# A change to a kernel

A Trainium2 kernel in raw Bass. Each change is traced through the code before it is run; then its result is given, and at the end why.

## The inputs

From the reference program:

~~~python
D_MODEL = 1024
BATCH = 1
SEQ = 512
DEPTH = 1
D_MIX = D_MODEL
MOBA_HEADS = 8
MOBA_HEAD_DIM = 64
D_MOBA = MOBA_HEADS * MOBA_HEAD_DIM
GMLP_GROUPS = 8
GMLP_GROUP_DIM = 64
D_GMLP = GMLP_GROUPS * GMLP_GROUP_DIM
D_IN_PROJ = 3 * D_MOBA + 2 * D_GMLP
MOBA_BLOCK = 256
MOBA_TOPK = 3
Q_CHUNK = 128
GMLP_CHUNK = 128
NUM_BUCKETS = 32
REL_MAX_DISTANCE = 128
D_FF = -(-(8 * D_MODEL) // (3 * 256)) * 256
EPS = 1e-6
NEG = -1e9
kernel_name = 'hybrid_moba_chunked_gmlp_block'
_drawn_inputs = setup_inputs
def setup_inputs(seed: int = 0) -> dict:
    key = jax.random.key(seed)
    ks = jax.random.split(key, 16)
    def nrm(k, shape, scale):
        return jax.random.normal(k, shape, jnp.float32) * scale
    return {
        'x': nrm(ks[0], (BATCH, SEQ, D_MODEL), 1.0),
        'rel_bias': nrm(ks[1], (NUM_BUCKETS, MOBA_HEADS), 0.3),
        'norm_mix': 1.0 + nrm(ks[2], (DEPTH, D_MODEL), 0.05),
        'w_in': nrm(ks[3], (DEPTH, D_MODEL, D_IN_PROJ), D_MODEL ** -0.5),
        'gmlp_ln_g': 1.0 + nrm(ks[4], (DEPTH, D_GMLP), 0.05),
        'gmlp_ln_b': nrm(ks[5], (DEPTH, D_GMLP), 0.02),
        'w_spatial': nrm(ks[6], (DEPTH, GMLP_GROUPS, GMLP_CHUNK, GMLP_CHUNK), GMLP_CHUNK ** -0.5),
        'b_spatial': 1.0 + nrm(ks[7], (DEPTH, GMLP_GROUPS, GMLP_CHUNK), 0.1),
        'out_norm_b': 1.0 + nrm(ks[8], (DEPTH, D_MOBA), 0.05),
        'out_norm_a': 1.0 + nrm(ks[9], (DEPTH, D_GMLP), 0.05),
        'w_out': nrm(ks[10], (DEPTH, D_MIX, D_MODEL), D_MIX ** -0.5),
        'norm_ffn': 1.0 + nrm(ks[11], (DEPTH, D_MODEL), 0.05),
        'w_gate': nrm(ks[12], (DEPTH, D_MODEL, D_FF), D_MODEL ** -0.5),
        'w_up': nrm(ks[13], (DEPTH, D_MODEL, D_FF), D_MODEL ** -0.5),
        'w_down': nrm(ks[14], (DEPTH, D_FF, D_MODEL), D_FF ** -0.5),
        'norm_final': 1.0 + nrm(ks[15], (D_MODEL,), 0.05),
    }
def setup_inputs(seed=0):
    import zlib
    import numpy as np
    out = dict(_drawn_inputs(seed))
    spreads = {}
    factors = {'gmlp_ln_g': 3.917, 'gmlp_ln_b': 21.745}
    for name, (base, spread) in spreads.items():
        noise = np.random.default_rng([zlib.crc32(name.encode()), seed]).standard_normal(out[name].shape)
        drawn = base * np.exp(spread * noise) if base else spread * noise
        out[name] = __import__('jax').numpy.asarray(drawn.astype(out[name].dtype))
    for name, factor in factors.items():
        out[name] = (out[name] * factor).astype(out[name].dtype)
    return out
~~~

## The kernel

This version passes the check below. Parts that the changes do not touch are left out, as marked.

~~~python
from contextlib import ExitStack
import numpy as np
import concourse.bass as bass
from concourse import mybir
P = 128
D = 1024
SEQ = 512
HEADS = 8
HD = 64
GROUPS = 8
GD = 64
HALF = 512
# ... lines 13 to 15 left out
EPS = 1e-6
NEG = -1e9
TT = SEQ // P
KT = D // P
RING = 4
CHUNK = 256
# ... lines 22 to 29 stand in the diff
ALU = mybir.AluOpType
ACT = mybir.ActivationFunctionType
GROUP_COL = [3 * HALF + HALF, 3 * HALF, 0, HALF, 2 * HALF]
# ... lines 33 to 35 left out
PT_AT = [0, 512, 896, 1152]
PT_Q0 = [0, 128, 256, 256]
PT_ALL = 1408
# ... lines 39 to 45 left out
def hybrid_layer(nc, x, rel_bias, norm_mix, w_in, gmlp_ln_g, gmlp_ln_b, w_spatial, b_spatial, out_norm_b,
                 out_norm_a, w_out, norm_ffn, w_gate, w_up, w_down, norm_final, out):
    with ExitStack() as ctx:
        def sb(name, shape, dt=F32):
            return ctx.enter_context(nc.sbuf_tensor(name, shape, dt))
        def sem(name):
            return ctx.enter_context(nc.semaphore(name))
        ps = ctx.enter_context(nc.psum_tensor("ps", [P, 8, HALF], F32))
        rel_dram = nc.dram_tensor("rel_by_distance", (HEADS, REL), F32, kind="Internal")
        xres = sb("xres", [P, TT, D])
        h_hi = sb("h_hi", [P, KT, SEQ], F32R)
        h_lo = sb("h_lo", [P, KT, SEQ], F32R)
        w_raw = sb("w_raw", [P, RING, 1024])
        w_hi = sb("w_hi", [P, RING, 1024], F32R)
        w_lo = sb("w_lo", [P, RING, 1024], F32R)
        gain = sb("gain", [P, D])
        q_hi = sb("q_hi", [P, 4, SEQ], F32R)
        q_lo = sb("q_lo", [P, 4, SEQ], F32R)
        k_hi = sb("k_hi", [P, 4, SEQ], F32R)
        k_lo = sb("k_lo", [P, 4, SEQ], F32R)
        v_hi = sb("v_hi", [P, TT, HALF], F32R)
        v_lo = sb("v_lo", [P, TT, HALF], F32R)
        ya_hi = sb("ya_hi", [P, 4, SEQ], F32R)
        ya_lo = sb("ya_lo", [P, 4, SEQ], F32R)
# ... lines 70 to 73 left out
        ident = sb("ident", [P, P])
        ones = sb("ones", [P, 2])
        small = sb("small", [P, 160])
        flat = bias[:, :, :].rearrange("p h s -> p (h s)")
        u_act = flat[:, 0:2048].rearrange("p (t c) -> p t c", t=TT)
        z_act = flat[:, 2048:4096].rearrange("p (t c) -> p t c", t=TT)
        wsp_raw = flat[:, 0:1024].rearrange("p (g s) -> p g s", g=GROUPS)
# ... lines 81 to 86 stand in the diff
        prob = work[:, :].rearrange("p (b n) -> p b n", b=2)
        silu = work[:, 0:2 * HALF].rearrange("p (f n) -> p f n", f=2)
        prod = work[:, 2 * HALF:4 * HALF].rearrange("p (f n) -> p f n", f=2)
        zn_hi, zn_lo = v_hi, v_lo
        wt_hi = ya_hi[:, 0:2, :].rearrange("p a (g t) -> p (a g) t", t=P)
        wt_lo = ya_lo[:, 0:2, :].rearrange("p a (g t) -> p (a g) t", t=P)
        pt_hi = h_hi[:, :, :].rearrange("p k s -> p (k s)")
        pt_lo = h_lo[:, :, :].rearrange("p k s -> p (k s)")
# ... lines 95 to 100 stand in the diff
        ss_a, ms_a, rs_a = small[:, 12:16], small[:, 16:20], small[:, 20:24]
        ms_b, rs_b = small[:, 24:28], small[:, 28:32]
        ms_z, rs_z = small[:, 32:36], small[:, 36:40]
        mv_z = small[:, 40:48].rearrange("p (t c) -> p t c", c=2)
        st_z = small[:, 48:72].rearrange("p (t c) -> p t c", c=6)
        half = small[:, 72:76]
        top = small[:, 76:84].rearrange("p (b t) -> p b t", b=2)
        neg_top = small[:, 84:92].rearrange("p (b t) -> p b t", b=2)
        total = small[:, 92:100].rearrange("p (b t) -> p b t", b=2)
        inv = small[:, 100:108].rearrange("p (b t) -> p b t", b=2)
# ... lines 111 to 117 stand in the diff
        ffn_landed = sem("ffn_landed")
        final_landed = sem("final_landed")
# ... lines 120 to 124 left out
        lnb_landed = sem("lnb_landed")
        na_landed = sem("na_landed")
# ... lines 127 to 132 stand in the diff
        const_step = sem("const_step")
        const_ready = sem("const_ready")
        rel_ready = sem("rel_ready")
        wsp_masked = sem("wsp_masked")
        ss_ready = sem("ss_ready")
        ms_ready = sem("ms_ready")
        rs_ready = sem("rs_ready")
        hn_ready = sem("hn_ready")
        hn_turned = sem("hn_turned")
        h_hi_ready = sem("h_hi_ready")
        h_lo_ready = sem("h_lo_ready")
# ... lines 144 to 161 left out
        v_lo_ready = sem("v_lo_ready")
# ... lines 163 to 170 left out
        ya_lo_ready = sem("ya_lo_ready")
        pt_zeroed = sem("pt_zeroed")
        scores_done = sem("scores_done")
        logits_ready = sem("logits_ready")
# ... lines 175 to 185 left out
        yb_lo_ready = sem("yb_lo_ready")
# ... lines 187 to 189 left out
        tile_done = sem("tile_done")
        x_added = sem("x_added")
        gu_done = sem("gu_done")
        silu_ready = sem("silu_ready")
# ... lines 194 to 199 stand in the diff
            return v.partition_broadcast(P)
        def w_unit(buf, i):
            return buf[:, i % RING, :]
        def pair(buf, i):
            return w_unit(buf, i).rearrange("p (k n) -> p k n", k=2)
        def quad(buf, i):
            return w_unit(buf, i).rearrange("p (k n) -> p k n", k=4)
        def rows_of(w, r, n, k):
# ... lines 208 to 223 stand in the diff
            sp.dma_start(xres[:, 3, :], x[3 * P:4 * P, :]).then_inc(x_landed[3], 16)
            for i in range(1, RING):
                load_in(i)
            sp.dma_start(wsp_raw, w_spatial.rearrange("g t s -> t g s")).then_inc(wsp_landed, 16)
            for i in range(RING, NIN):
                load_in(i)
# ... lines 230 to 245 stand in the diff
                              .then_inc(w_landed[(LOOP0 + i) % RING], 16)
                        else:
                            r = (it * 2 + cc) * CHUNK + (j - 4) * P
                            sp.dma_start(w_unit(w_raw, LOOP0 + i), w_down[bass.ds(r, P), :])\
                              .then_inc(w_landed[(LOOP0 + i) % RING], 16)
            last = LOOP0 + 6 * (CHUNKS - 1)
# ... lines 252 to 261 stand in the diff
            pool.memset(half, -0.5).then_inc(const_step, 1)
            pool.memset(ones[:, :], 1.0).then_inc(const_step, 1)
# ... lines 264 to 266 left out
            def power(ss, ms, rs, ready, n, ms_sem, rs_sem, at, width):
                pool.wait_ge(ready, n)
                pool.tensor_scalar(ms, ss, 1.0 / width, EPS, ALU.mult, ALU.add).then_inc(ms_sem, 1)
                pool.wait_ge(ms_sem, at)
                pool.tensor_tensor(rs, ms, half[:, 0:rs.shape[1]], ALU.pow).then_inc(rs_sem, 1)
# ... lines 272 to 277 stand in the diff
            pool.wait_ge(hn_turned, TT)
            pool.dma_start(ln_g, row(gmlp_ln_g)).then_inc(lng_landed, 16)
            pool.dma_start(ln_b, row(gmlp_ln_b)).then_inc(lnb_landed, 16)
# ... lines 281 to 297 left out
            pool.wait_ge(rel_stored, 16)
            for f in range(HEADS // 2):
# ... lines 300 to 305 stand in the diff
                pool.tensor_tensor(sq_sum, sq_sum, sq_new, ALU.add).then_inc(yb_sq_added, 1)
            pool.wait_ge(yb_ms, 1)
            pool.tensor_tensor(rs_b, ms_b, half, ALU.pow).then_inc(yb_rs, 1)
            pool.wait_ge(yb_ss, 1)
            pool.dma_start(gain[:, :], row(norm_ffn)).then_inc(ffn_landed, 16)
            for t in range(TT):
                power(ss_2[:, t:t + 1], ms_2[:, t:t + 1], rs_2[:, t:t + 1], ss_ready, TT + t + 1, ms_ready,
                      rs_ready, TT + t + 1, D)
# ... lines 314 to 324 stand in the diff
            act.dma_start(norm_b, out_norm_b.rearrange("(f p) -> p f", p=P),
                          allow_slow_non_contiguous=True).then_inc(nb_landed, 16)
            def split_hi(i):
                act.wait_ge(w_landed[i % RING], 16 * (i // RING + 1))
                if i >= RING:
                    act.wait_ge(w_used, i - RING + 1)
                act.activation(w_unit(w_hi, i), w_unit(w_raw, i), ACT.Copy).then_inc(w_hi_ready, 1)
            def square_x(t):
                act.wait_ge(x_landed[t], 16)
                act.activation(ps[:, 2 * t:2 * t + 2, :], xres[:, t, :].rearrange("p (b n) -> p b n", b=2),
                               ACT.Square, accum_out=ss_x[:, t:t + 1]).then_inc(ss_ready, 1)
            def h_evac(t, n, bank):
                act.wait_ge(hn_turned, n)
# ... lines 338 to 347 stand in the diff
            split_hi(1)
            h_evac(2, 3, 4)
# ... lines 350 to 355 left out
            for e in range(1, NIN):
# ... lines 357 to 383 left out
                if e == 17:
                    act.wait_ge(ya_raw, GROUPS)
                    for c in range(TT):
                        act.activation(u_act[:, c, :], z_act[:, c, :], ACT.Square,
                                       accum_out=ss_a[:, c:c + 1]).then_inc(ya_ss, 1)
                if e == 19:
# ... lines 390 to 398 stand in the diff
                if h >= 2:
                    act.wait_ge(pv_done, h - 1)
# ... lines 401 to 403 left out
                at = b * PT_ALL + PT_AT[kt] + kt * P - PT_Q0[kt]
# ... lines 405 to 416 left out
            for s in range(HEADS + 2):
# ... lines 418 to 420 left out
                if s < HEADS:
                    b = s % 2
                    act.wait_ge(top_ready, s + 1)
                    for t in range(TT):
                        p_t = prob[:, b, P_AT[t]:P_AT[t] + (t + 1) * P]
                        act.activation(p_t, p_t, ACT.Exp, bias=neg_top[:, b, t:t + 1],
                                       accum_out=total[:, b, t:t + 1]).then_inc(exp_done, 1)
# ... lines 428 to 456 stand in the diff
                def split_c(j):
                    i = LOOP0 + 6 * cc + j
                    if it is None:
                        split_hi(i)
                        return
                    act.wait_ge(w_landed[i % RING], (it * 3 + (i // RING + 1)) * 16)
# ... lines 463 to 474 stand in the diff
                for f in range(2):
                    act.wait_ge(prod_ready, c * 2 + (f + 1))
# ... lines 477 to 490 stand in the diff
                dve.wait_ge(w_hi_ready, i + 1)
                dve.tensor_tensor(w_unit(w_lo, i), w_unit(w_raw, i), w_unit(w_hi, i).bitcast(F32),
                                  ALU.subtract).then_inc(w_lo_ready, 1)
# ... lines 494 to 501 stand in the diff
                                  ps[:, bank:bank + 2, :].rearrange("p b (k s) -> p (b k) s", s=P),
# ... lines 503 to 521 stand in the diff
                dve.tensor_tensor(zn_lo[:, t, :], z_act[:, t, :], zn_hi[:, t, :].bitcast(F32),
                                  ALU.subtract).then_inc(zn_lo_ready, 1)
# ... lines 524 to 537 left out
            for e in range(1, NIN):
# ... lines 539 to 571 left out
                if e == 18:
                    dve.wait_ge(na_landed, 16)
                    dve.wait_ge(ya_rs, 1)
                    for c in range(TT):
                        dve.scalar_tensor_tensor(out=z_act[:, c, :], in0=z_act[:, c, :], scalar=rs_a[:, c:c + 1],
                                                 in1=norm_a, op0=ALU.mult, op1=ALU.mult).then_inc(ya_scaled, 1)
                if e == 19:
                    for f in range(4):
# ... lines 580 to 595 stand in the diff
                    dve.tensor_tensor(dst, ps[:, 3, :], dst, ALU.add).then_inc(x_added, 1)
# ... lines 597 to 604 stand in the diff
                at = (h % 2) * PT_ALL + PT_AT[kt] + kt * P - PT_Q0[kt]
                dve.wait_ge(pt_hi_ready, 4 * h + kt + 1)
                dve.tensor_tensor(pt_lo[:, at:at + n], ps[:, kt % 2, kt * P:SEQ], pt_hi[:, at:at + n].bitcast(F32),
                                  ALU.subtract).then_inc(pt_lo_ready, 1)
            for s in range(HEADS + 2):
# ... lines 610 to 629 left out
                if s < HEADS:
# ... lines 631 to 633 left out
                    dve.wait_ge(inv_ready, s + 1)
# ... lines 635 to 645 stand in the diff
                    dve.scalar_tensor_tensor(out=yb_lo[r:r + HD, f, :], in0=ps[r:r + HD, 2, :],
# ... lines 647 to 670 stand in the diff
                    if it is None:
                        split_lo(i)
                        return
                    dve.wait_ge(w_hi_ready, unit_wait(it, 6 * cc + j))
# ... lines 675 to 699 stand in the diff
                dst = xres[:, t, n * HALF:(n + 1) * HALF]
                dve.wait_ge(tile_done, c * 8 + (17 + j))
                dve.wait_ge(x_added, c * 8 + (9 + j))
                dve.tensor_tensor(dst, ps[:, 4 + j % 4, :], dst, ALU.add).then_inc(x_added, 1)
            ffn(0, None, -1)
            with dve.Fori(0, (CHUNKS - 1) // 2) as it:
# ... lines 706 to 717 stand in the diff
                (a_hi, a_lo), (b_hi, b_lo) = a, b
                sa, sbb = at
                first = pe.matmul(dst, a_hi[sa], b_hi[sbb], start=start, stop=False)
                if frees:
                    first.then_inc(w_used, 1)
                pe.matmul(dst, a_hi[sa], b_lo[sbb], start=False, stop=False)
                return pe.matmul(dst, a_lo[sa], b_hi[sbb], start=False, stop=stop)
            H, W = (h_hi, h_lo), (w_hi, w_lo)
# ... lines 726 to 740 stand in the diff
                if i == 4:
# ... lines 742 to 744 left out
                if i == 12:
# ... lines 746 to 753 stand in the diff
                        for kk in range(2):
                            last = mm3(ps[:, bank + m, :], w2(i), H,
# ... lines 756 to 782 left out
                if i == 18:
                    pe.wait_ge(ya_scaled, 4)
                    for f in range(4):
                        for c in range(TT):
# ... lines 787 to 834 stand in the diff
                pe.wait_ge(pt_lo_ready, 4 * h + 4)
                if h == 0:
                    pe.wait_ge(pt_zeroed, 4)
                else:
                    pe.wait_ge(yb_lo_ready, h)
                for kt in range(TT):
                    at = b * PT_ALL + PT_AT[kt]
                    n = SEQ - PT_Q0[kt]
                    last = mm3(ps[:, 2, PT_Q0[kt]:SEQ], (v_hi, v_lo), (pt_hi, pt_lo),
# ... lines 844 to 896 stand in the diff
                for j in range(8):
                    t, n = j // 2, j % 2
                    pe.wait_ge(x_added, c * 8 + (13 + j))
                    for f in range(2):
                        i = units + f
                        last = mm3(ps[:, 4 + j % 4, :], (act_hi, act_lo), (w_unit(w_hi, i), w_unit(w_lo, i)),
                                   ((everything, 2 * par + f, slice(t * P, (t + 1) * P)),
                                    (everything, slice(n * HALF, (n + 1) * HALF))), f == 0, f == 1, j + f == 0)
                        if j == 7 and f == 0:
                            last.then_inc(w_used, 1)
                    last.then_inc(tile_done, 1)
            with pe.Fori(0, (CHUNKS - 1) // 2) as it:
# ... lines 909 to 922 stand in the diff
    import numpy as _np
# ... lines 924 to 939 left out
~~~

## The check

Each version is built for the chip and then run in the instruction-level simulator with its race detector on. The run must end, and the outputs must be finite and agree with the reference within bounds. A version can fail by a data race, a semaphore race, a deadlock, NaN or inf, wrong values, a read of memory that it has not written, or a refusal by the build. The simulator fills memory that was never written with NaN and refuses most reads of bytes that still belong to an earlier tile.

## Change 1, to the kernel above

~~~diff
--- before.py
+++ after.py
@@ -22,8 +22,9 @@
 CHUNKS = D_FF // CHUNK
 NIN = 20
 NOUT = 8
-G0 = NIN + NOUT
-LOOP0 = G0 + 4
+LOOP0 = NIN + NOUT
+BY_POOL = 2
+BANK0 = [7, 4, 5, 6]
 REL = SEQ + P - 1
 F32 = mybir.dt.float32
 F32R = mybir.dt.float32r
@@ -81,6 +82,7 @@
         rel_row = flat[0:HEADS, 3072:3072 + REL]
         rel_tab = flat[0:HEADS, 3072 + REL:3072 + REL + BUCKETS]
         hn = work[:, 0:2 * D].rearrange("p (b d) -> p b d", b=2)
+        hn_more = flat[:, 1024:3072].rearrange("p (b d) -> p b d", b=2)
         ln_g = work[:, 0:HALF]
         ln_b = work[:, HALF:2 * HALF]
         norm_a = work[:, 2 * HALF:3 * HALF]
@@ -95,6 +97,9 @@
         sq_new = gain[:, 0:HALF]
         sq_sum = gain[:, HALF:2 * HALF]
         act_hi, act_lo = q_hi, q_lo
+        side_raw = [flat[:, 1024 * i:1024 * (i + 1)] for i in range(4)]
+        side_hi = [b[:, 2 * i:2 * i + 2, :].rearrange("p a n -> p (a n)") for b in (k_hi, ya_hi) for i in range(2)]
+        side_lo = [b[:, 2 * i:2 * i + 2, :].rearrange("p a n -> p (a n)") for b in (k_lo, ya_lo) for i in range(2)]
         ss_x = small[:, 0:4]
         ms_x = small[:, 4:8]
         rs_x = small[:, 8:12]
@@ -111,7 +116,9 @@
         b_sp = small[:, 108:116]
         norm_b = small[:, 116:120]
         ss_2, ms_2, rs_2 = small[:, 120:124], small[:, 124:128], small[:, 128:132]
-        ss_3, ms_3, rs_3 = small[:, 132:136], small[:, 136:140], small[:, 140:144]
+        ss_3 = small[:, 132:140].rearrange("p (t n) -> p t n", n=2)
+        ms_3 = small[:, 140:148].rearrange("p (t n) -> p t n", n=2)
+        rs_3 = small[:, 148:152]
         x_landed = [sem(f"x_landed{t}") for t in range(TT)]
         w_landed = [sem(f"w_landed{s}") for s in range(RING)]
         mix_landed = sem("mix_landed")
@@ -127,6 +134,11 @@
         rel_stored = sem("rel_stored")
         bias_landed = [sem(f"bias_landed{f}") for f in range(HEADS // 2)]
         out_landed = sem("out_landed")
+        side_landed = [sem(f"side_landed{i}") for i in range(4)]
+        side_hi_ready = sem("side_hi_ready")
+        gate_lo_ready = sem("gate_lo_ready")
+        up_lo_ready = sem("up_lo_ready")
+        first_lo_ready = sem("first_lo_ready")
         w_hi_ready = sem("w_hi_ready")
         w_lo_ready = sem("w_lo_ready")
         w_used = sem("w_used")
@@ -194,6 +206,9 @@
         prod_ready = sem("prod_ready")
         a_hi_ready = sem("a_hi_ready")
         a_lo_ready = sem("a_lo_ready")
+        half_ready = sem("half_ready")
+        half_mean = sem("half_mean")
+        last_rs_ready = sem("last_rs_ready")
         fin_ready = sem("fin_ready")
         block = ctx.enter_context(nc.Block())
         def row(v):
@@ -208,16 +223,28 @@
             return w[r:r + k * P, n].rearrange("(k p) n -> p k n", p=P)
         def unit_wait(it, j):
             return it * 12 + (LOOP0 + j + 1)
+        def wait_split(eng, i):
+            if i < BY_POOL:
+                eng.wait_ge(first_lo_ready, i + 1)
+            else:
+                eng.wait_ge(w_lo_ready, i + 1 - BY_POOL)
+        def out_place(j):
+            return divmod(j, 4) if j < 8 else ((j - 8) % 2, (j - 8) // 2)
+        def out_bank(j):
+            return 3 if j < 8 else [4, 5, 6, 7, 3, 4, 5, 6][j - 8]
+        def proj_row(i):
+            return hn[:, i, :] if i < 2 else hn_more[:, i - 2, :]
         @block.sync
         def _(sp):
             def load(i, src, dst=None):
                 if i >= RING:
-                    sp.wait_ge(w_lo_ready, i - RING + 1)
+                    wait_split(sp, i - RING)
                 sp.dma_start(pair(w_raw, i) if dst is None else dst, src).then_inc(w_landed[i % RING], 16)
             def load_in(i):
                 n = GROUP_COL[i // 4]
                 load(i, rows_of(w_in, (i % 4) * 2 * P, slice(n, n + HALF), 2))
             sp.dma_start(xres[:, 0, :], x[0:P, :]).then_inc(x_landed[0], 16)
+            sp.dma_start(gain[:, :], row(norm_mix)).then_inc(mix_landed, 16)
             sp.dma_start(xres[:, 1, :], x[P:2 * P, :]).then_inc(x_landed[1], 16)
             load_in(0)
             sp.dma_start(xres[:, 2, :], x[2 * P:3 * P, :]).then_inc(x_landed[2], 16)
@@ -230,16 +257,17 @@
             for i in range(NOUT):
                 r, n = OUT_AT[i]
                 load(NIN + i, rows_of(w_out, r, slice(n, n + HALF), 2))
-            for j in range(2):
-                load(G0 + j, rows_of(w_gate, j * 4 * P, slice(0, CHUNK), 4), quad(w_raw, G0 + j))
-            for j in range(2):
-                load(G0 + 2 + j, rows_of(w_up, j * 4 * P, slice(0, CHUNK), 4), quad(w_raw, G0 + 2 + j))
+            for i in range(4):
+                sp.wait_ge(logits_ready, 8 * i + 8)
+                sp.dma_start(side_raw[i].rearrange("p (k n) -> p k n", k=4),
+                             rows_of(w_gate if i < 2 else w_up, (i % 2) * 4 * P, slice(0, CHUNK), 4))\
+                  .then_inc(side_landed[i], 16)
             with sp.Fori(0, (CHUNKS - 1) // 2) as it:
                 for cc in range(2):
                     cols = bass.ds((it * 2 + 1 + cc) * CHUNK, CHUNK)
                     for j in range(6):
                         i = 6 * cc + j
-                        sp.wait_ge(w_lo_ready, unit_wait(it, i - RING))
+                        sp.wait_ge(w_lo_ready, unit_wait(it, i - RING - BY_POOL))
                         if j < 4:
                             w = w_gate if j < 2 else w_up
                             sp.dma_start(quad(w_raw, LOOP0 + i), rows_of(w, (j % 2) * 4 * P, cols, 4))\
@@ -252,10 +280,11 @@
             for j in range(2):
                 r = (CHUNKS - 1) * CHUNK + j * P
                 load(last + j, w_down[r:r + P, :], w_unit(w_raw, last + j))
-            for t in range(TT):
-                sp.wait_ge(fin_ready, t + 1)
-                sp.dma_start(out[t * P:(t + 1) * P, :], xres[:, t, :]).then_inc(out_landed, 16)
-            sp.wait_ge(out_landed, 16 * TT)
+            for j in range(2 * TT):
+                t, n = j // 2, slice(j % 2 * HALF, (j % 2 + 1) * HALF)
+                sp.wait_ge(fin_ready, j + 1)
+                sp.dma_start(out[t * P:(t + 1) * P, n], xres[:, t, n]).then_inc(out_landed, 16)
+            sp.wait_ge(out_landed, 16 * 2 * TT)
         @block.gpsimd
         def _(pool):
             pool.memset(ident[:, :], 0.0).then_inc(const_step, 1)
@@ -272,6 +301,11 @@
             for t in range(TT):
                 power(ss_x[:, t:t + 1], ms_x[:, t:t + 1], rs_x[:, t:t + 1], ss_ready, t + 1, ms_ready, rs_ready,
                       t + 1, D)
+                if t >= TT - BY_POOL:
+                    i = t - (TT - BY_POOL)
+                    pool.wait_ge(w_hi_ready, i + 1)
+                    pool.tensor_tensor(w_unit(w_lo, i), w_unit(w_raw, i), w_unit(w_hi, i).bitcast(F32),
+                                       ALU.subtract).then_inc(first_lo_ready, 1)
             pool.wait_ge(wsp_landed, 16)
             pool.affine_select(out=wsp_raw, in_=wsp_raw, compare_op=ALU.is_ge, fill=0.0, base=0,
                                pattern=[[0, GROUPS], [-1, P]], channel_multiplier=1).then_inc(wsp_masked, 1)
@@ -300,6 +334,11 @@
                 src = bass.AP(rel_dram, 2 * f * REL, [[1, P], [REL, 2], [1, SEQ]])
                 pool.dma_start(bias[:, 2 * f:2 * f + 2, :], src).then_inc(bias_landed[f], 16)
             for f in range(1, 4):
+                if f == 3:
+                    for i in range(2):
+                        pool.wait_ge(side_hi_ready, i + 1)
+                        pool.tensor_tensor(side_lo[i], side_raw[i], side_hi[i].bitcast(F32), ALU.subtract)\
+                            .then_inc(gate_lo_ready, 1)
                 pool.wait_ge(yb_sq, 2 * f + 2)
                 if f > 1:
                     pool.wait_ge(yb_sq_added, f - 1)
@@ -314,11 +353,18 @@
             pool.wait_ge(hn_ready, 2 * TT)
             pool.dma_start(gain[:, :], row(norm_final)).then_inc(final_landed, 16)
             for t in range(TT):
-                power(ss_3[:, t:t + 1], ms_3[:, t:t + 1], rs_3[:, t:t + 1], ss_ready, 2 * TT + t + 1, ms_ready,
-                      rs_ready, 2 * TT + t + 1, D)
+                pool.wait_ge(half_ready, 2 * t + 1)
+                pool.tensor_scalar(ms_3[:, t, 0:1], ss_3[:, t, 0:1], 1.0 / D, EPS, ALU.mult, ALU.add)\
+                    .then_inc(half_mean, 1)
+                pool.wait_ge(half_mean, 2 * t + 1)
+                pool.wait_ge(half_ready, 2 * t + 2)
+                pool.tensor_scalar(ms_3[:, t, 1:2], ss_3[:, t, 1:2], 1.0 / D, ms_3[:, t, 0:1], ALU.mult, ALU.add)\
+                    .then_inc(half_mean, 1)
+                pool.wait_ge(half_mean, 2 * t + 2)
+                pool.tensor_tensor(rs_3[:, t:t + 1], ms_3[:, t, 1:2], half[:, 0:1], ALU.pow)\
+                    .then_inc(last_rs_ready, 1)
         @block.scalar
         def _(act):
-            act.dma_start(gain[:, :], row(norm_mix)).then_inc(mix_landed, 16)
             act.dma_start(rel_tab, rel_bias.rearrange("b h -> h b"),
                           allow_slow_non_contiguous=True).then_inc(rel_landed, 16)
             act.dma_start(b_sp, b_spatial.rearrange("g t -> t g"), allow_slow_non_contiguous=True).then_inc(bsp_landed, 16)
@@ -338,10 +384,11 @@
                 act.activation(h_hi[:, :, t * P:(t + 1) * P],
                                ps[:, bank:bank + 2, :].rearrange("p b (k s) -> p (b k) s", s=P),
                                ACT.Copy).then_inc(h_hi_ready, 1)
+            act.preload_act_table(ACT.Gelu_apprx_tanh)
             square_x(0)
             square_x(1)
+            h_evac(0, 1, 0)
             split_hi(0)
-            h_evac(0, 1, 0)
             square_x(2)
             h_evac(1, 2, 2)
             square_x(3)
@@ -390,9 +437,18 @@
                     for f in range(4):
                         act.wait_ge(ya_turned, f + 1)
                         act.activation(ya_hi[:, f, :], ps[:, 4 + f, :], ACT.Copy).then_inc(ya_hi_ready, 1)
-            for t in range(TT):
+            def v_evac(t):
                 act.wait_ge(proj_done, 16 + t + 1)
                 act.activation(v_hi[:, t, :], ps[:, t, :], ACT.Copy).then_inc(v_hi_ready, 1)
+            v_evac(0)
+            v_evac(1)
+            def side_split(i):
+                act.wait_ge(side_landed[i], 16)
+                if i < 2:
+                    act.wait_ge(scores_done, 16 * (i + 1))
+                else:
+                    act.wait_ge(tile_done, 8)
+                act.activation(side_hi[i], side_raw[i], ACT.Copy).then_inc(side_hi_ready, 1)
             def turned_hi(h, kt):
                 b = h % 2
                 act.wait_ge(p_turned, 4 * h + kt + 1)
@@ -428,29 +484,36 @@
                 if 0 <= s - 1 < HEADS:
                     turned_hi(s - 1, 2)
                     turned_hi(s - 1, 3)
-                if s == 4:
+                if s == 0:
+                    v_evac(2)
+                    v_evac(3)
+                if s == 3:
                     split_hi(23)
+                if s == 5:
+                    split_hi(24)
                 if s == 6:
-                    split_hi(24)
                     split_hi(25)
+                if s == 7:
+                    side_split(0)
+                if s == 8:
+                    split_hi(26)
+                    split_hi(27)
                 if s >= 2:
                     yb_evac(s - 2)
-            split_hi(26)
-            split_hi(27)
-            def square_rows(t, n, added, ss):
-                act.wait_ge(x_added, added)
-                if t >= 2 and n < 2 * TT:
-                    act.wait_ge(hn_turned, n - 1)
-                elif t >= 2:
-                    act.wait_ge(ss_ready, n - 1)
-                act.activation(hn[:, t % 2, :], xres[:, t, :], ACT.Square,
-                               accum_out=ss[:, t:t + 1]).then_inc(ss_ready, 1)
-            split_hi(G0)
-            split_hi(G0 + 1)
+                if s == 8:
+                    side_split(1)
+            side_split(2)
+            side_split(3)
             for t in range(TT):
                 if t >= 2:
                     h_evac(t - 2, TT + t - 1, 2 * (t % 2))
-                square_rows(t, TT + t, 8 + 4 + t + 1, ss_2)
+                act.wait_ge(x_added, 8 + 2 * t + 2)
+                if t >= 2:
+                    act.wait_ge(hn_turned, TT + t - 1)
+                act.activation(hn[:, t % 2, :], xres[:, t, :], ACT.Square,
+                               accum_out=ss_2[:, t:t + 1]).then_inc(ss_ready, 1)
+            split_hi(LOOP0)
+            split_hi(LOOP0 + 1)
             h_evac(2, TT + 3, 0)
             h_evac(3, TT + 4, 2)
             def ffn(c, it, cc):
@@ -463,12 +526,13 @@
                     act.wait_ge(w_used, unit_wait(it, 6 * cc + j - RING))
                     act.activation(w_unit(w_hi, i), w_unit(w_raw, i), ACT.Copy).then_inc(w_hi_ready, 1)
                 par = (1 + cc) % 2
-                bank = 4 if it is None else 0
-                split_c(2 if it is not None else 4)
-                split_c(3 if it is not None else 5)
+                banks = BANK0 if it is None else range(4)
+                if it is not None:
+                    split_c(2)
+                    split_c(3)
                 for f in range(2):
                     act.wait_ge(gu_done, c * 4 + (f + 1))
-                    act.activation(silu[:, f, :], ps[:, bank + f, :], ACT.Silu).then_inc(silu_ready, 1)
+                    act.activation(silu[:, f, :], ps[:, banks[f], :], ACT.Silu).then_inc(silu_ready, 1)
                 if it is not None:
                     split_c(4)
                     split_c(5)
@@ -477,14 +541,20 @@
                     if it is not None:
                         act.wait_ge(tile_done, (c - 1) * 8 + 16)
                     act.activation(act_hi[:, 2 * par + f, :], prod[:, f, :], ACT.Copy).then_inc(a_hi_ready, 1)
-                split_c(6)
-                split_c(7)
+                if it is not None:
+                    split_c(6)
+                    split_c(7)
             ffn(0, None, -1)
             with act.Fori(0, (CHUNKS - 1) // 2) as it:
                 for cc in range(2):
                     ffn(it * 2 + (1 + cc), it, cc)
-            for t in range(TT):
-                square_rows(t, 2 * TT + t, 16 + 8 * (CHUNKS - 1) + 2 * t + 2, ss_3)
+            for j in range(2 * TT):
+                t, n = j // 2, slice(j % 2 * HALF, (j % 2 + 1) * HALF)
+                act.wait_ge(x_added, 16 + 8 * (CHUNKS - 1) + j + 1)
+                if j >= 4:
+                    act.wait_ge(half_ready, j - 3)
+                act.activation(hn[:, t % 2, n], xres[:, t, n], ACT.Square,
+                               accum_out=ss_3[:, t, j % 2:j % 2 + 1]).then_inc(half_ready, 1)
         @block.vector
         def _(dve):
             def split_lo(i):
@@ -494,8 +564,7 @@
             def norm_rows(t, n, rs, dst):
                 dve.wait_ge(rs_ready, n + 1)
                 dve.scalar_tensor_tensor(out=dst, in0=xres[:, t, :], scalar=rs[:, t:t + 1], in1=gain[:, :],
-                                         op0=ALU.mult, op1=ALU.mult)\
-                   .then_inc(hn_ready if n < 2 * TT else fin_ready, 1)
+                                         op0=ALU.mult, op1=ALU.mult).then_inc(hn_ready, 1)
             def h_evac(t, n, bank):
                 dve.wait_ge(h_hi_ready, n)
                 dve.tensor_tensor(h_lo[:, :, t * P:(t + 1) * P],
@@ -503,19 +572,15 @@
                                   h_hi[:, :, t * P:(t + 1) * P].bitcast(F32), ALU.subtract)\
                    .then_inc(h_lo_ready, 1)
             dve.wait_ge(mix_landed, 16)
-            norm_rows(0, 0, rs_x, hn[:, 0, :])
-            norm_rows(1, 1, rs_x, hn[:, 1, :])
-            split_lo(0)
+            norm_rows(0, 0, rs_x, proj_row(0))
+            norm_rows(1, 1, rs_x, proj_row(1))
             h_evac(0, 1, 0)
-            dve.wait_ge(hn_turned, 1)
-            norm_rows(2, 2, rs_x, hn[:, 0, :])
+            norm_rows(2, 2, rs_x, proj_row(2))
             h_evac(1, 2, 2)
-            dve.wait_ge(hn_turned, 2)
-            norm_rows(3, 3, rs_x, hn[:, 1, :])
-            split_lo(1)
+            norm_rows(3, 3, rs_x, proj_row(3))
             h_evac(2, 3, 4)
+            h_evac(3, 4, 6)
             split_lo(2)
-            h_evac(3, 4, 6)
             split_lo(3)
             def zn_split(t):
                 dve.wait_ge(zn_hi_ready, t + 1)
@@ -580,16 +645,14 @@
                         dve.wait_ge(ya_hi_ready, f + 1)
                         dve.tensor_tensor(ya_lo[:, f, :], ps[:, 4 + f, :], ya_hi[:, f, :].bitcast(F32),
                                           ALU.subtract).then_inc(ya_lo_ready, 1)
-            for t in range(TT):
+            def v_evac(t):
                 dve.wait_ge(v_hi_ready, t + 1)
                 dve.tensor_tensor(v_lo[:, t, :], ps[:, t, :], v_hi[:, t, :].bitcast(F32),
                                   ALU.subtract).then_inc(v_lo_ready, 1)
-            for b in range(2):
-                for buf in (pt_hi, pt_lo):
-                    at = b * PT_ALL + PT_AT[3]
-                    dve.memset(buf[:, at:at + P].bitcast(F32), 0.0).then_inc(pt_zeroed, 1)
+            v_evac(0)
+            v_evac(1)
             def add_tile(j):
-                n, t = j % 8 // 4, j % 4
+                n, t = out_place(j)
                 dve.wait_ge(tile_done, j + 1)
                 dst = xres[:, t, n * HALF:(n + 1) * HALF]
                 if j < 8:
@@ -597,8 +660,8 @@
                 else:
                     if j == 8:
                         dve.wait_ge(yb_rs, 1)
-                    dve.wait_ge(x_added, j - 7)
-                    dve.scalar_tensor_tensor(out=dst, in0=ps[:, 4 + j % 4, :], scalar=rs_b[:, t:t + 1], in1=dst,
+                    dve.wait_ge(x_added, 8)
+                    dve.scalar_tensor_tensor(out=dst, in0=ps[:, out_bank(j), :], scalar=rs_b[:, t:t + 1], in1=dst,
                                              op0=ALU.mult, op1=ALU.add).then_inc(x_added, 1)
             def turned_lo(h, kt):
                 n = (TT - kt) * P
@@ -635,11 +698,22 @@
                     for t in range(TT):
                         p_t = prob[:, b, P_AT[t]:P_AT[t] + (t + 1) * P]
                         dve.tensor_scalar(p_t, p_t, inv[:, b, t:t + 1], None, ALU.mult).then_inc(p_ready, 1)
-                if s == 4:
+                if s == 0:
+                    v_evac(2)
+                    v_evac(3)
+                    for bb in range(2):
+                        for buf in (pt_hi, pt_lo):
+                            at = bb * PT_ALL + PT_AT[3]
+                            dve.memset(buf[:, at:at + P].bitcast(F32), 0.0).then_inc(pt_zeroed, 1)
+                if s == 3:
                     split_lo(23)
+                if s == 5:
+                    split_lo(24)
                 if s == 6:
-                    split_lo(24)
                     split_lo(25)
+                if s == 8:
+                    split_lo(26)
+                    split_lo(27)
                 if s >= 2:
                     h, r, f = s - 2, (s % 2) * HD, (s - 2) // 2
                     dve.wait_ge(yb_sq, h + 1)
@@ -647,24 +721,32 @@
                                              scalar=norm_b[r:r + HD, f:f + 1],
                                              in1=yb_hi[r:r + HD, f, :].bitcast(F32),
                                              op0=ALU.mult, op1=ALU.subtract).then_inc(yb_lo_ready, 1)
-            split_lo(26)
-            split_lo(27)
+            def up_split(i):
+                dve.wait_ge(side_hi_ready, i + 1)
+                dve.tensor_tensor(side_lo[i], side_raw[i], side_hi[i].bitcast(F32), ALU.subtract)\
+                    .then_inc(up_lo_ready, 1)
+            up_split(2)
             dve.wait_ge(yb_ss, 1)
             dve.tensor_scalar(ms_b, ps[:, 0, 0:TT], 1.0 / HALF, EPS, ALU.mult, ALU.add).then_inc(yb_ms, 1)
-            for j in range(8, 12):
+            up_split(3)
+            dve.wait_ge(ffn_landed, 16)
+            for j in range(8, 11):
                 add_tile(j)
-            split_lo(G0)
-            split_lo(G0 + 1)
-            dve.wait_ge(ffn_landed, 16)
+            norm_rows(0, TT, rs_2, hn[:, 0, :])
+            add_tile(11)
             add_tile(12)
-            for t in range(TT):
-                if t + 1 < TT:
-                    add_tile(13 + t)
-                if t >= 2:
-                    h_evac(t - 2, TT + t - 1, 2 * (t % 2))
-                norm_rows(t, TT + t, rs_2, hn[:, t % 2, :])
+            norm_rows(1, TT + 1, rs_2, hn[:, 1, :])
+            add_tile(13)
+            h_evac(0, TT + 1, 0)
+            add_tile(14)
+            norm_rows(2, TT + 2, rs_2, hn[:, 0, :])
+            h_evac(1, TT + 2, 2)
+            add_tile(15)
+            norm_rows(3, TT + 3, rs_2, hn[:, 1, :])
             h_evac(2, TT + 3, 0)
             h_evac(3, TT + 4, 2)
+            split_lo(LOOP0)
+            split_lo(LOOP0 + 1)
             def ffn(c, it, cc):
                 def split_c(j):
                     i = LOOP0 + 6 * cc + j
@@ -675,25 +757,26 @@
                     dve.tensor_tensor(w_unit(w_lo, i), w_unit(w_raw, i), w_unit(w_hi, i).bitcast(F32),
                                       ALU.subtract).then_inc(w_lo_ready, 1)
                 par = (1 + cc) % 2
-                bank = 4 if it is None else 0
-                split_c(2 if it is not None else 4)
-                split_c(3 if it is not None else 5)
+                banks = BANK0 if it is None else range(4)
                 if it is not None:
+                    split_c(2)
+                    split_c(3)
                     split_c(4)
                     split_c(5)
                 for f in range(2):
                     dve.wait_ge(gu_done, c * 4 + (3 + f))
                     dve.wait_ge(silu_ready, c * 2 + (f + 1))
-                    dve.tensor_tensor(prod[:, f, :], silu[:, f, :], ps[:, bank + 2 + f, :], ALU.mult)\
+                    dve.tensor_tensor(prod[:, f, :], silu[:, f, :], ps[:, banks[2 + f], :], ALU.mult)\
                        .then_inc(prod_ready, 1)
                 for f in range(2):
                     dve.wait_ge(a_hi_ready, c * 2 + (f + 1))
                     dve.tensor_tensor(act_lo[:, 2 * par + f, :], prod[:, f, :],
                                       act_hi[:, 2 * par + f, :].bitcast(F32), ALU.subtract).then_inc(a_lo_ready, 1)
-                split_c(6)
-                split_c(7)
                 if it is not None:
-                    for j in range(8):
+                    split_c(6)
+                    add_down(c - 1, 0)
+                    split_c(7)
+                    for j in range(1, 8):
                         add_down(c - 1, j)
             def add_down(c, j):
                 t, n = j // 2, j % 2
@@ -706,12 +789,17 @@
                 for cc in range(2):
                     ffn(it * 2 + (1 + cc), it, cc)
             dve.wait_ge(final_landed, 16)
+            def last_rows(t):
+                dve.wait_ge(last_rs_ready, t + 1)
+                for n in (slice(0, HALF), slice(HALF, D)):
+                    dve.scalar_tensor_tensor(out=xres[:, t, n], in0=xres[:, t, n], scalar=rs_3[:, t:t + 1],
+                                             in1=gain[:, n], op0=ALU.mult, op1=ALU.mult).then_inc(fin_ready, 1)
             for t in range(TT):
                 add_down(CHUNKS - 1, 2 * t)
                 add_down(CHUNKS - 1, 2 * t + 1)
                 if t > 0:
-                    norm_rows(t - 1, 2 * TT + t - 1, rs_3, xres[:, t - 1, :])
-            norm_rows(TT - 1, 3 * TT - 1, rs_3, xres[:, TT - 1, :])
+                    last_rows(t - 1)
+            last_rows(TT - 1)
         @block.tensor
         def _(pe):
             def mm3(dst, a, b, at, start, stop, frees=False):
@@ -726,15 +814,26 @@
             everything = slice(None)
             def w2(i):
                 return pair(w_hi, i), pair(w_lo, i)
-            def turn_rows(t, n, bank):
+            def turn_rows(rows, n, bank):
                 pe.wait_ge(hn_ready, n)
                 for k in range(KT):
                     last = pe.transpose(ps[:, bank + k // 4, (k % 4) * P:(k % 4 + 1) * P],
-                                        hn[:, t % 2, k * P:(k + 1) * P], ident[:, :])
+                                        rows[:, k * P:(k + 1) * P], ident[:, :])
                 last.then_inc(hn_turned, 1)
             pe.wait_ge(const_ready, 1)
             for t in range(TT):
-                turn_rows(t, t + 1, 2 * t)
+                turn_rows(proj_row(t), t + 1, 2 * t)
+            def scores(h):
+                f, r = h // 2, slice((h % 2) * HD, (h % 2 + 1) * HD)
+                for t in range(TT):
+                    if h == 0:
+                        pe.wait_ge(ya_lo_ready, t + 1)
+                    else:
+                        pe.wait_ge(logits_ready, 4 * (h - 1) + t + 1)
+                    n = max((t + 1) * P, 256)
+                    mm3(ps[:, 4 + t, 0:n], (q_hi, q_lo), (k_hi, k_lo),
+                        ((r, f, slice(t * P, (t + 1) * P)), (r, f, slice(0, n))), True, True, h == 1 and t == 0)\
+                        .then_inc(scores_done, 1)
             for i in range(NIN):
                 group, j = divmod(i, 4)
                 bank = 4 * (group % 2)
@@ -746,8 +845,10 @@
                     pe.wait_ge(u_gelu, 4)
                 if i == 16:
                     pe.wait_ge(q_lo_ready, 4)
-                pe.wait_ge(w_lo_ready, i + 1)
+                wait_split(pe, i)
                 for m in range(4):
+                    if i == NIN - 1 and m == 2:
+                        scores(0)
                     if i == 0:
                         pe.wait_ge(h_lo_ready, m + 1)
                     if group in (2, 3):
@@ -787,48 +888,39 @@
                             last = pe.transpose(ps[:, 4 + f, c * P:(c + 1) * P], z_act[:, c, f * P:(f + 1) * P],
                                                 ident[:, :])
                         last.then_inc(ya_turned, 1)
-            def out_tile(j):
-                n, t = j % 8 // 4, j % 4
+            def out_tile(j, tiles):
+                n, t = out_place(j)
                 y = (ya_hi, ya_lo) if j < 8 else (yb_hi, yb_lo)
-                first = NIN + 2 * (j // 4)
-                bank = 3 if j < 8 else 4 + j % 4
-                if 0 < j < 8:
+                first = NIN + 2 * n + (0 if j < 8 else 4)
+                bank = out_bank(j)
+                if j == 0:
+                    pe.wait_ge(v_lo_ready, 4)
+                elif j < 8:
                     pe.wait_ge(x_added, j)
-                if j >= 12:
-                    pe.wait_ge(x_added, j - 3)
-                for k in range(4):
+                elif j >= 12:
+                    pe.wait_ge(x_added, 8 if j == 12 else j - 4)
+                for k in tiles:
                     i = first + k // 2
-                    pe.wait_ge(w_lo_ready, i + 1)
-                    if j == 8 and k == 3:
-                        pe.wait_ge(yb_lo_ready, HEADS)
+                    wait_split(pe, i)
                     last = mm3(ps[:, bank, :], y, w2(i),
                                ((everything, k, slice(t * P, (t + 1) * P)), (everything, k % 2)), k == 0, k == 3,
-                               k == 0 and j in (4, 8, 12))
+                               k == 0 and j == 15)
                     if k == 1 and t == 3:
                         last.then_inc(w_used, 1)
                     if k == 3:
                         last.then_inc(tile_done, 1)
-            def scores(h):
-                f, r = h // 2, slice((h % 2) * HD, (h % 2 + 1) * HD)
-                for t in range(TT):
-                    if h == 0:
-                        pe.wait_ge(ya_lo_ready, t + 1)
-                    else:
-                        pe.wait_ge(logits_ready, 4 * (h - 1) + t + 1)
-                    n = max((t + 1) * P, 256)
-                    mm3(ps[:, 4 + t, 0:n], (q_hi, q_lo), (k_hi, k_lo),
-                        ((r, f, slice(t * P, (t + 1) * P)), (r, f, slice(0, n))), True, True, h + t == 0)\
-                        .then_inc(scores_done, 1)
             def turn_prob(h, kt):
                 n = 4 * h + kt
                 if n == 0:
-                    pe.wait_ge(v_lo_ready, 4)
+                    pe.wait_ge(v_lo_ready, 2)
                 if n >= 2:
                     pe.wait_ge(pt_lo_ready, n - 1)
                 for t in range(kt, TT):
                     pe.wait_ge(p_ready, 4 * h + t + 1)
                     at = P_AT[t] + kt * P
                     last = pe.transpose(ps[:, kt % 2, t * P:(t + 1) * P], prob[:, h % 2, at:at + P], ident[:, :])
+                    if h % 4 == 3 and kt == 2 and t == 2:
+                        last.then_inc(w_used, 1)
                 last.then_inc(p_turned, 1)
             def values(h):
                 f, b = h // 2, h % 2
@@ -844,53 +936,61 @@
                                ((everything, kt, slice(f * P, (f + 1) * P)), (everything, slice(at, at + n))),
                                kt == 0, kt == 3)
                 last.then_inc(pv_done, 1)
-            for s in range(HEADS + 2):
+            for s in range(1, HEADS + 1):
                 if s < HEADS:
                     scores(s)
-                if 0 <= s - 1 < HEADS:
-                    turn_prob(s - 1, 0)
-                    turn_prob(s - 1, 1)
-                    out_tile(s - 1)
-                    turn_prob(s - 1, 2)
-                    turn_prob(s - 1, 3)
+                turn_prob(s - 1, 0)
+                turn_prob(s - 1, 1)
+                out_tile(s - 1, range(4))
+                turn_prob(s - 1, 2)
+                turn_prob(s - 1, 3)
                 if s >= 2:
                     values(s - 2)
-            out_tile(8)
+            pe.wait_ge(yb_lo_ready, HEADS - 2)
+            for j in range(8, 12):
+                out_tile(j, range(3))
+            values(HEADS - 1)
+            out_tile(12, range(3))
+            pe.wait_ge(yb_lo_ready, HEADS)
+            for j in range(8, 12):
+                out_tile(j, [3])
             pe.wait_ge(yb_sq_added, 3)
             for t in range(TT):
                 last = pe.matmul(ps[:, 0, t:t + 1], sq_sum[:, t * P:(t + 1) * P], ones[:, 0:1],
                                  start=True, stop=True)
             last.then_inc(yb_ss, 1)
-            for j in range(9, 15):
-                out_tile(j)
-            turn_rows(0, TT + 1, 0)
-            out_tile(15)
-            turn_rows(1, TT + 2, 2)
-            def half_of(units, f, s, bank, frees):
+            out_tile(12, [3])
+            out_tile(13, range(4))
+            turn_rows(hn[:, 0, :], TT + 1, 0)
+            out_tile(14, range(4))
+            pe.wait_ge(x_added, 13)
+            turn_rows(hn[:, 1, :], TT + 2, 2)
+            out_tile(15, range(4))
+            def gate_up(parts, f, s, bank, frees, used):
                 for k in range(KT):
-                    i = units + k // 4
-                    last = mm3(ps[:, bank, s], (quad(w_hi, i), quad(w_lo, i)), H,
+                    hi, lo = parts[k // 4]
+                    last = mm3(ps[:, bank, s], (hi, lo), H,
                                ((everything, k % 4, slice(f * P, (f + 1) * P)), (everything, k, s)),
                                k == 0, k == KT - 1, frees and k == 0)
-                    if f == 1 and k == 3 and s.stop == SEQ:
+                    if used and k == 3:
                         last.then_inc(w_used, 1)
                 return last
+            side = [(a.rearrange("p (k n) -> p k n", k=4), b.rearrange("p (k n) -> p k n", k=4))
+                    for a, b in zip(side_hi, side_lo)]
             pe.wait_ge(h_lo_ready, TT + 2)
             for m in range(4):
+                pe.wait_ge(x_added, 12 + m if m == 0 else 13 + m)
                 if m < 2:
-                    pe.wait_ge(x_added, 13 + m)
+                    pe.wait_ge(gate_lo_ready, 2)
                 else:
-                    pe.wait_ge(x_added, 16)
-                pe.wait_ge(w_lo_ready, G0 + 2 * (m // 2) + 2)
-                half_of(G0 + 2 * (m // 2), m % 2, slice(0, 256), 4 + m, m == 0)
-                if m == 1:
-                    pe.wait_ge(h_lo_ready, TT + 1)
-                    turn_rows(2, TT + 3, 0)
-                    pe.wait_ge(h_lo_ready, TT + 2)
-                    turn_rows(3, TT + 4, 2)
+                    pe.wait_ge(up_lo_ready, 2)
+                gate_up(side[2 * (m // 2):], m % 2, slice(0, 256), BANK0[m], False, False)
+                if m < 2:
+                    pe.wait_ge(h_lo_ready, TT + 1 + m)
+                    turn_rows(hn[:, m, :], TT + 3 + m, 2 * m)
             pe.wait_ge(h_lo_ready, TT + 4)
             for m in range(4):
-                half_of(G0 + 2 * (m // 2), m % 2, slice(256, SEQ), 4 + m, m == 2).then_inc(gu_done, 1)
+                gate_up(side[2 * (m // 2):], m % 2, slice(256, SEQ), BANK0[m], False, False).then_inc(gu_done, 1)
             def down(c, par, units, ready):
                 pe.wait_ge(a_lo_ready, c * 2 + 2)
                 ready()
@@ -909,14 +1009,15 @@
                 for cc in range(2):
                     c = it * 2 + (1 + cc)
                     for m in range(4):
-                        pe.wait_ge(w_lo_ready, unit_wait(it, 6 * cc + 2 * (m // 2) + 1))
+                        pe.wait_ge(w_lo_ready, unit_wait(it, 6 * cc + 2 * (m // 2) + 1 - BY_POOL))
                         pe.wait_ge(silu_ready if m < 2 else prod_ready, c * 2 - (1 - m % 2))
-                        half_of(LOOP0 + 6 * cc + 2 * (m // 2), m % 2, slice(0, SEQ), m, m % 2 == 0)\
-                            .then_inc(gu_done, 1)
+                        i = LOOP0 + 6 * cc + 2 * (m // 2)
+                        gate_up([(quad(w_hi, i), quad(w_lo, i)), (quad(w_hi, i + 1), quad(w_lo, i + 1))],
+                                m % 2, slice(0, SEQ), m, m % 2 == 0, m % 2 == 1).then_inc(gu_done, 1)
                     down(c - 1, cc, LOOP0 + 6 * cc + 4,
-                         lambda: pe.wait_ge(w_lo_ready, unit_wait(it, 6 * cc + 5)))
+                         lambda: pe.wait_ge(w_lo_ready, unit_wait(it, 6 * cc + 5 - BY_POOL)))
             last = LOOP0 + 6 * (CHUNKS - 1)
-            down(CHUNKS - 1, (CHUNKS - 1) % 2, last, lambda: pe.wait_ge(w_lo_ready, last + 2))
+            down(CHUNKS - 1, (CHUNKS - 1) % 2, last, lambda: pe.wait_ge(w_lo_ready, last + 2 - BY_POOL))
 _INS = ['x', 'rel_bias', 'norm_mix', 'w_in', 'gmlp_ln_g', 'gmlp_ln_b', 'w_spatial', 'b_spatial', 'out_norm_b',
         'out_norm_a', 'w_out', 'norm_ffn', 'w_gate', 'w_up', 'w_down', 'norm_final']
 def kernel(**inputs):
~~~

### Trace

1. The hunks in order.
- Constants: LOOP0 becomes 28, with BY_POOL and BANK0 added.
- Aliases: hn_more is flat 1024:3072. side_raw lies on bias, side_hi/side_lo on k and ya.
- small: ss_3, ms_3 and rs_3 now span columns 132 to 152 of 160.
- Semaphores: side_landed, side_hi_ready, gate_lo_ready, up_lo_ready, first_lo_ready, half_ready, half_mean, last_rs_ready.
- sync: the gain load moves here, side loads replace the G0 loads, output goes out in half rows.
- gpsimd: splits units 0 and 1 and the gate side tiles; final mean in two halves.
- scalar: table preload; v_evac, weight and side splits reordered; half-row squares.
- vector: norm/evac order, moved memsets, new add_tile order, add_down interleaved, last_rows.
- tensor: scores(0) inside unit 19, out_tile in parts, w_used carriers moved, gate_up on side tiles.

2. Is w_lo_ready still counted right? Vector now splits from unit 2, so unit i gives count i-1, which is `i + 1 - BY_POOL`. Loop load 28 waits `unit_wait(0, -6)` = 23, which is unit 24, the earlier holder of its slot. Chunk 1 gate waits `unit_wait(0, -1)` = 28, which is unit 29. The final down waits last, which is unit last+1. These counts are exact.

3. Does w_used still free units in order? Unit 19 was freed at scores(0), which now sits before unit 19's last matmuls. The increment moved to `h == 1 and t == 0`, after unit 19. Then:
- out_tile(3), k=1 frees 20; turn_prob(3,2) frees 21.
- out_tile(7) frees 22; turn_prob(7,2) frees 23, giving 24.
- j=14 (n=0, t=3), k=1 frees 24; j=15, k=0 frees 25 and k=1 frees 26, giving 27.
- gate_up at c=1, m=0 frees 27, giving 28; m=1 frees 28, m=2 frees 29, m=3 frees 30, the first down matmul 31, and j=7 frees 32.

split_hi(28) needs 25, split_hi(29) needs 26, and the loop's splits of 30 and 31 need 27 and 28. TensorE matmuls complete in program order, as the Trainium skill's TensorE page states, so each increment covers the earlier reads.

4. Start-up. Can the first splits deadlock? Scalar runs square 0, square 1, h_evac(0), split_hi(0), square 2, h_evac(1), square 3, split_hi(1). Pool does power(2), then waits w_hi_ready 1; split_hi(0) precedes square 2 on scalar. Power(3) then needs square 3, with nothing circular. hn_more is written by vector and read by the transposes. wsp_raw is 0:1024 and rel_row starts at 3072, so neither overlaps. u_act and z_act writes follow projection matmuls issued after the transposes.

5. scores(0) at unit 19, m=2, writes banks 4 to 7 after `pe.wait_ge(ya_lo_ready, t + 1)`, the last reader of each bank; v accumulates in 0 to 3. turn_prob(0) writes banks 0 and 1 after v_lo_ready 2, out_tile(0) writes bank 3 after v_lo_ready 4, and values(0) follows in bank 2. The memsets of pt touch h_hi/h_lo; vector reaches them after v_hi_ready 4, hence after the last projection read. Scalar's turned_hi(0) follows v_evac(3) in its own queue. Vector's v_evac(2) waits on scalar's end of s=0, which needs exps already released and `proj_done` 19 and 20, from unit 19's last matmuls, issued after scores(0). The lines issuing the bias DMAs' guards are left out.

6. Side tiles. side_raw[i] covers heads 2i and 2i+1; `logits_ready, 8 * i + 8` ends their reads. side_hi[0] and [1] overwrite k tiles 2i and 2i+1, used by heads 4i to 4i+3; `scores_done, 16 * (i + 1)` closes that. side_hi[2] and [3] overwrite ya after tile_done 8. Each lo write waits on the hi count, so it inherits the order. Pool blocks at f=3 until side_hi_ready 2, given at the end of scalar's s=8; yb_sq_added 2 was given before. No loop forms.

7. Out tiles in parts. j=8..11 hold open groups in banks 4 to 7, j=12 in bank 3, values(7) in bank 2, the sums in bank 0: one open accumulation per bank, so no `first_mm` clears another. k below 3 reads heads 0 to 5, covered by yb_lo_ready 6; k=3 waits 8. Units 24 to 27 are split at s=5, 6 and 8, before yb_evac(7), so PE is not starved. values(7) waits yb_lo_ready 7, made in vector's s=8. Bank reuse: j=12 waits x_added 8, j=13 waits 9 (bank 4), 14 waits 10, 15 waits 11. All match.

8. Second norm. Square t waits x_added 8+2t+2: 10, 12, 14, 16, and out_place orders tiles as (t, n), so both halves are present. Vector's norm_rows(0) after tile 10 needs only x_added 10. turn_rows(hn 1) writes banks 2 and 3 after x_added 13, when bank 3's tile 12 has been read. hn 0 is rewritten by square 2 after hn_turned 5. gate_up m takes banks 7, 4, 5, 6 after 12, 14, 15, 16: the right tiles (11, 13, 14, 15). Rows 2 and 3 turn into banks 0 to 3 after h_lo_ready 5 and 6.

9. Loop. Does add_down between split_c(6) and split_c(7) stall? split_hi of j=7 needs the first down matmul, which needs only a_lo and x_added already given. Down j=4 waits for add_down(0), which does not depend on split 7. Banks 4 to 7 are free once a_lo_ready 2 shows silu and prod read. add_down's x_added 9+j now names the very tile 8+j in the new order.

10. Tail. Half squares reuse hn after half_ready j-3. The last a_lo read of prod precedes x_added 97 on vector. Pool waits on half_mean between its dependent ops; EPS enters once. The gain is reloaded after hn_ready 8, and fin_ready follows the (t, n) order of the stores. The per-partition scalar from ms_3 is fp32. The Trainium skill does not say whether `preload_act_table` takes that function by name; it only adds a table load.

11. No place fails on the printed lines. The riskiest new access is side_hi over k and ya, closed by `act.wait_ge(scores_done, 16 * (i + 1))` and `act.wait_ge(tile_done, 8)`. What remains is the unseen guards of the bias loads and the vector loop's hidden add_tile place. The forecast is a pass.

Verdict before the run: it passes the check (chance of passing: 80 in 100).

### Result

The version passed the check.

## Why change 1 passed

A near version failed with a data race:

~~~text
PsumBankConflict: PSUM bank conflict (core 0): PE WRITE(ps) and the earlier DVE READ(ps) both use PSUM bank 3, partitions 0-31, and nothing orders them: the earlier instruction is DVE instruction #257 and engine PE is only synchronized with DVE instructions through #256.
[cut]
~~~

From that version to this one:

~~~diff
--- before.py
+++ after.py
@@ -731,10 +731,17 @@
             up_split(3)
             dve.wait_ge(ffn_landed, 16)
-            for t in range(TT):
-                add_tile(8 + 2 * t)
-                add_tile(9 + 2 * t)
-                if t >= 2:
-                    h_evac(t - 2, TT + t - 1, 2 * (t % 2))
-                norm_rows(t, TT + t, rs_2, hn[:, t % 2, :])
+            for j in range(8, 11):
+                add_tile(j)
+            norm_rows(0, TT, rs_2, hn[:, 0, :])
+            add_tile(11)
+            add_tile(12)
+            norm_rows(1, TT + 1, rs_2, hn[:, 1, :])
+            add_tile(13)
+            h_evac(0, TT + 1, 0)
+            add_tile(14)
+            norm_rows(2, TT + 2, rs_2, hn[:, 0, :])
+            h_evac(1, TT + 2, 2)
+            add_tile(15)
+            norm_rows(3, TT + 3, rs_2, hn[:, 1, :])
             h_evac(2, TT + 3, 0)
             h_evac(3, TT + 4, 2)
@@ -957,4 +964,5 @@
             turn_rows(hn[:, 0, :], TT + 1, 0)
             out_tile(14, range(4))
+            pe.wait_ge(x_added, 13)
             turn_rows(hn[:, 1, :], TT + 2, 2)
             out_tile(15, range(4))
~~~

The tightest place is PSUM bank 3. `out_bank(12)` is 3, and `turn_rows(hn[:, 1, :], TT + 2, 2)` transposes into banks 2 and 3. The Vector engine reads bank 3 in `add_tile(12)`, whose increment makes `x_added` 13. `pe.wait_ge(x_added, 13)`, directly before that turn, orders the two.

In the near version that wait is missing and the loop runs `norm_rows(1)` after tile 11 but before tile 12. `hn_ready` 6 therefore says nothing about `add_tile(12)`, and `out_tile(14)` waits only for `x_added` 10. The message fits: PE is synchronized through DVE #256, likely `norm_rows(1)`, and the unordered read #257 is likely `add_tile(12)`. The message does not name those lines.

The version that passes also places `norm_rows(1)` after `add_tile(12)`, so `hn_ready` 6 comes later than that read in the Vector queue too. Either alteration alone was not run.

The rule comes from the message and agrees with the PSUM page: two engines must not be on one bank and 32-partition quadrant unordered. The wait cannot hang: tile 12's `tile_done` is issued before tiles 13 and 14. On a chip, not run.

The trace in hindsight. The forecast was right. Step 8 decided it: "turn_rows(hn 1) writes banks 2 and 3 after x_added 13, when bank 3's tile 12 has been read" is the ordering that the near version lacks. It did not mention that the new place of `norm_rows(1)` also helps. Step 11 ranked the side tiles as riskiest, while the near failure was at bank 3. No step's conclusion is false, but step 9's "needs only a_lo and x_added already given" leaves out a wait: the first down matmul also waits in `ready()` for `w_lo_ready`, which the Vector engine gives by `split_c(5)`, earlier in its queue than `add_down` and `split_c(7)`. Recounted: thirteen additions through tile 12, `w_used` 27 after tile 15, and final squares from `x_added` 97. Steps 5 and 11 flagged unseen lines, the bias load guards and the hidden `add_tile` calls; the pass settles them for the simulator only.

To carry over. When output tiles are renumbered over PSUM banks, check for each later write, transposes included, that its wait counts the last Vector read of every bank it spans; a wait on another result covers that read only if the result is issued after it.
